# A change to a kernel

A Trainium2 kernel in Tile for eight cores. Each change is traced through the code before it is run; then its result is given, and at the end why.

## The inputs

From the reference program:

~~~python
D_MODEL = 1024
BATCH = 1
SEQ = 512
DEPTH = 1
DEC_BATCH = 1
DEC_SEQ = 512
PAST_LEN = 128
HEAD_DIM = 64
MIX_WIDTH = D_MODEL
A_WIDTH = MIX_WIDTH // 2
B_WIDTH = MIX_WIDTH - A_WIDTH
A_HEADS = A_WIDTH // HEAD_DIM
A_KV_HEADS = A_HEADS // 4
A_GROUP = A_HEADS // A_KV_HEADS
B_HEADS = B_WIDTH // HEAD_DIM
Q_BLOCK = 128
GRID_W = 64
WIN_ROWS = 8
WIN_COLS = 16
ROPE_THETA = 10000.0
ROPE_AXIS_DIM = HEAD_DIM // 2
D_FF = 4 * D_MODEL
EPS = 1e-6
IN_COLS = A_WIDTH + 2 * A_KV_HEADS * HEAD_DIM + 3 * B_WIDTH
kernel_name = "hybrid_gqa_axialrope_natten_encoder"
_drawn_inputs = setup_float32
def setup_float32(seed: int = 0) -> dict:
    key = jax.random.key(0)
    ks = jax.random.split(key, 16)
    f32 = jnp.float32
    def gain(k, shape):
        return (1.0 + 0.02 * jax.random.normal(k, shape)).astype(f32)
    def weight(k, shape, fan_in):
        return (jax.random.normal(k, shape) * fan_in ** -0.5).astype(f32)
    return {
        "x_prompt": jax.random.normal(ks[0], (BATCH, SEQ, D_MODEL), f32),
        "x_sample": jax.random.normal(ks[1], (DEC_BATCH, DEC_SEQ, D_MODEL), f32),
        "norm_attn_g": gain(ks[2], (DEPTH, D_MODEL)),
        "w_in": weight(ks[3], (DEPTH, D_MODEL, IN_COLS), D_MODEL),
        "q_norm_g": gain(ks[4], (DEPTH, HEAD_DIM)),
        "k_norm_g": gain(ks[5], (DEPTH, HEAD_DIM)),
        "nat_rel_bias": (0.1 * jax.random.normal(ks[6], (DEPTH, B_HEADS, 2 * WIN_ROWS - 1, 2 * WIN_COLS - 1))).astype(f32),
        "out_norm_a_g": gain(ks[7], (DEPTH, A_WIDTH)),
        "out_norm_b_g": gain(ks[8], (DEPTH, B_WIDTH)),
        "w_out": weight(ks[9], (DEPTH, MIX_WIDTH, D_MODEL), MIX_WIDTH),
        "norm_mlp_g": gain(ks[10], (DEPTH, D_MODEL)),
        "w_up": weight(ks[11], (DEPTH, D_MODEL, D_FF), D_MODEL),
        "w_down": weight(ks[12], (DEPTH, D_FF, D_MODEL), D_FF),
        "final_norm_g": gain(ks[13], (D_MODEL,)),
    }
def setup_float32(seed=0):
    import zlib
    import numpy as np
    out = dict(_drawn_inputs(seed))
    spreads = {}
    factors = {'q_norm_g': 5.538,
     'k_norm_g': 4.674,
     'out_norm_a_g': 5.317,
     'out_norm_b_g': 5.513,
     'norm_mlp_g': 3.856,
     'final_norm_g': 2.729}
    for name, (base, spread) in spreads.items():
        noise = np.random.default_rng([zlib.crc32(name.encode()), seed]).standard_normal(out[name].shape)
        drawn = base * np.exp(spread * noise) if base else spread * noise
        out[name] = __import__('jax').numpy.asarray(drawn.astype(out[name].dtype))
    for name, factor in factors.items():
        out[name] = (out[name] * factor).astype(out[name].dtype)
    return out
def setup_inputs():
    return {k: jnp.asarray(v).astype(jnp.bfloat16) for k, v in setup_float32(0).items()}
~~~

## The kernel

This version passes the check below.

~~~python
from contextlib import ExitStack
import numpy as np
import concourse.bass as bass
from concourse import mybir
BF = mybir.dt.bfloat16
FH = mybir.dt.float16
F32 = mybir.dt.float32
ACTF = mybir.ActivationFunctionType
OP = mybir.AluOpType
AX = mybir.AxisListType
EPS = 1e-6
BIG = 1e30
GROUPS = [list(range(8))]
def input_shard_spec():
    eight = ("core_a", "core_b", "hbm")
    return {
        "nat_rel_bias": (None, eight, None, None),
        "w_up": (None, None, eight),
        "w_down": (None, eight, None),
    }
def _tables():
    p = np.arange(128)
    pos = np.zeros((128, 4, 2))
    for j in range(4):
        n = j * 128 + p
        pos[:, j, 0] = (n % 64) // 8
        pos[:, j, 1] = (n // 64) * 8 + n % 8
    fr = 10000.0 ** (-np.arange(16, dtype=np.float32) / 16)
    ang = pos[:, :, :, None] * fr
    cos = np.concatenate([np.cos(ang)] * 2, axis=2).reshape(128, 4, 64)
    sin = np.concatenate([-np.sin(ang), np.sin(ang)], axis=2).reshape(128, 4, 64)
    ident = np.eye(128)
    rev = ident[::-1]
    same = (p[:, None] // 4 == p[None, :] // 4) / 1024
    q = 127 - p
    qc = (q // 64) * 8 + q % 8
    delta = np.arange(32)[None, :] - qc[:, None] - 8
    ok = (delta >= -8) & (delta <= 7)
    mask = np.where(ok, 0.0, -1.0)[:, None, :].repeat(8, axis=1).reshape(128, 256)
    a = np.concatenate([ident, cos.reshape(128, 256), sin.reshape(128, 256), mask, rev, same], axis=1)
    return np.ascontiguousarray(a.astype(np.float16))
def kernel(tc, ins, outs):
    nc = tc.nc
    T, V, S, G, SP = nc.tensor, nc.vector, nc.scalar, nc.gpsimd, nc.sync
    consts = nc.inline_tensor(_tables(), name="consts")
    relpad = nc.dram_tensor("relpad", [1, 512], BF)
    relexp = nc.dram_tensor("relexp", [16, 15, 32], BF)
    zeros = nc.inline_tensor(np.zeros((1, 64), np.uint16), name="zeros")[:, :].bitcast(BF)
    with (tc.sbuf_pool(name="sb", bufs=1) as sb, tc.sbuf_pool(name="wk", bufs=2) as wk,
          tc.psum_pool(name="ps", bufs=4) as psp):
        def ps(shape, dt=F32, tag="mm"):
            return psp.tile(shape, dt, tag=tag, name="ps_" + tag)
        def t(shape, dt, name):
            return sb.tile(shape, dt, name=name)
        hT = [t([128, 8, 8, 64], BF, f"hT{s}") for s in range(2)]
        rsT = t([8, 2, 128], F32, "rsT")
        xgT = [t([128, 8, 8, 64], BF, f"xgT{s}") for s in range(2)]
        Y = [t([128, 2, 4, 64], BF, f"Y{s}") for s in range(2)]
        pieces = (((0, 2), (2, 2)), ((0, 2), (2, 1), (3, 1)))
        mo = [[t([64 * n, 8, 256], BF, f"mo{s}{b}") for b, n in pieces[s]] for s in range(2)]
        go = [[t([64 * n, 8, 256], BF, f"go{s}{b}") for b, n in pieces[s]] for s in range(2)]
        cst = t([128, 256 * 3 + 128 * 3], FH, "cst")
        gin_b = t([128, 8], BF, "gin_b")
        graw = t([128, 2, 64], BF, "graw")
        x = t([128, 1024], BF, "x")
        w = t([128, 8, 3, 2, 64], BF, "w")
        trev = t([128, 8, 32], BF, "trev")
        wo = t([128, 8, 1024], BF, "wo")
        wu = t([128, 8, 512], BF, "wu")
        wd = t([128, 4, 1024], BF, "wd")
        go_b = t([128, 8], BF, "go_b")
        gm_b = t([128, 8], BF, "gm_b")
        gf = t([128, 256], BF, "gf")
        win = ins["w_in"][0].rearrange("(p kb) c -> p kb c", kb=8)
        SP.dma_start(out=cst[:], in_=consts[:, :])
        G.dma_start(out=graw[:, 0], in_=bass.AP(ins["q_norm_g"], 0, [[0, 128], [1, 64]]))
        G.dma_start(out=graw[:, 1], in_=bass.AP(ins["k_norm_g"], 0, [[0, 128], [1, 64]]))
        G.dma_start(out=gin_b[:], in_=ins["norm_attn_g"].rearrange("o (p kb) -> p (o kb)", kb=8))
        pid = nc.partition_id()
        for s, nm in ((0, "x_prompt"), (1, "x_sample")):
            src = ins[nm].rearrange("o (r c) f -> (o r) c f", r=8)[:, bass.ds(pid * 8, 8), :]
            (S if s else SP).dma_start(out=x[s * 64:(s + 1) * 64, :], in_=src)
        S.preload_act_table_set("natural_log_exp_and_others")
        def load_w(cols):
            for m, b, lo, width in cols:
                idx = pid // 4 if width == 128 else pid
                SP.dma_start(out=w[:, :, m, b, :], in_=win[:, :, lo:lo + width][:, :, bass.ds(idx * 64, 64)])
        load_w(((0, 0, 0, 512), (1, 0, 512, 128), (0, 1, 768, 512), (1, 1, 1280, 512)))
        G.dma_start(out=relpad[:, 0:8], in_=zeros[:, 0:8])
        G.dma_start(out=relpad[:, 473:512], in_=zeros[:, 0:39])
        G.dma_start(out=relpad[:, 8:473], in_=ins["nat_rel_bias"].rearrange("o h a b -> (o h) (a b)"))
        def late_loads(after):
            for tile, src in ((wo[:, 0:4, :], ins["w_out"][0, 0:512, :].rearrange("(r dh) o -> r dh o", dh=4)),
                              (wo[:, 4:8, :], ins["w_out"][0, 512:1024, :].rearrange("(r dh) o -> r dh o", dh=4)),
                              (wu[:], ins["w_up"][0].rearrange("(kb p) c -> p kb c", p=128)),
                              (wd[:], ins["w_down"][0].rearrange("(kb p) c -> p kb c", p=128))):
                G.tensor_copy(out=tile[0:1, 0, 0:1], in_=after)
                SP.dma_start(out=tile, in_=src)
            for m, nm in ((0, "out_norm_a_g"), (1, "out_norm_b_g")):
                G.dma_start(out=go_b[:, m * 4:m * 4 + 4], in_=ins[nm].rearrange("o (r dh) -> r (o dh)", dh=4))
            G.dma_start(out=gm_b[:], in_=ins["norm_mlp_g"].rearrange("o (kb p) -> p (o kb)", p=128), allow_slow_non_contiguous=True)
            G.dma_start(out=gf[:], in_=bass.AP(ins["final_norm_g"], 0, [[0, 32], [256, 4], [1, 256]]))
        gqk = t([128, 2, 2, 2, 16], BF, "gqk")
        def const_tile(val, name):
            c = t([128, 1], F32, name)
            V.memset(c[:], val)
            return c
        eps = const_tile(EPS, "eps")
        zero = const_tile(0.0, "zero")
        ones = t([128, 128], BF, "ones")
        V.memset(ones[:], 1.0 / 512)
        warm = t([128, 512], BF, "warm")
        V.memset(warm[:], 0.0)
        identb = t([128, 128], BF, "identb")
        identh = cst[:, 0:128]
        identf = t([128, 128], F32, "identf")
        cosc = cst[:, 128:384].rearrange("p (j d) -> p j d", j=4)
        sinc = cst[:, 384:640].rearrange("p (j d) -> p j d", j=4)
        revb = t([128, 128], BF, "revb")
        same = t([128, 128], F32, "same")
        mask = t([128, 256], F32, "mask")
        tabC = t([128, 4, 2, 64], FH, "tabC")
        tabS = t([128, 4, 2, 64], FH, "tabS")
        kz = [[t([128, 512], FH, f"kz{m}{s}") for s in range(2)] for m in range(2)]
        bias_e = t([128, 2, 2, 8, 8], BF, "bias_e")
        def rstd(out, ss, scale=1.0):
            S.activation(out, ss, ACTF.Ln, bias=eps[0:ss.shape[0]], scale=scale)
            S.activation(out, out, ACTF.Exp, bias=zero[0:ss.shape[0]], scale=-0.5)
        cc_ctx = tc.collective(replica_groups=GROUPS, sems=26,
                               shared_outs=[a[:] for a in hT + [rsT] + xgT + Y + mo[0] + mo[1] + go[0] + go[1]])
        with cc_ctx as cc:
            sems = iter(cc.sems)
            def send(out, in_, **kw):
                sem = next(sems)
                inc = cc.remote_dma_broadcast_einops(out, in_, remote_sem=sem, **kw)
                cc.wait_inc(sem, inc, acquire=[out])
            junk = t([128, 1024], BF, "junk")
            ss0 = t([128, 1], F32, "ss0")
            rs0 = t([128, 1], F32, "rs0")
            rsmine = t([1, 2, 2, 64], F32, "rsmine")
            hmine = t([128, 8, 2, 64], BF, "hmine")
            wf = t([128, 8, 3, 2, 64], FH, "wf")
            bias_s = t([128, 8, 32], BF, "bias_s")
            ginq = t([128, 8], BF, "ginq")
            E = mybir.EngineType
            order = ExitStack()
            order.enter_context(tc.manual_schedule(engines={E.PE, E.DVE, E.Activation, E.SP, E.Pool}))
            if True:
                V.tensor_copy(out=identb[:], in_=identh)
                V.tensor_copy(out=identf[:], in_=identh)
                def warmup(n):
                    wps = ps([128, 512])
                    for _ in range(n):
                        T.matmul(wps[:], lhsT=warm[:, 0:128], rhs=warm[:], start=True, stop=True)
                def fold(cols):
                    for m, b in cols:
                        src = w[:, :, m, b, :]
                        g_ = ginq if (m, b) == (0, 1) else gin_b
                        if m < 2 and b == 0:
                            for h in range(2):
                                V.tensor_tensor(out=wf[:, :, m, 0, h * 32:h * 32 + 32].rearrange("p k (a f) -> p k a f", a=2),
                                                in0=src.rearrange("p k (a h f) -> p k h a f", a=2, h=2)[:, :, h],
                                                in1=g_[:].unsqueeze(2).unsqueeze(3).to_broadcast([128, 8, 2, 16]), op=OP.mult)
                        else:
                            (G if m == 2 else V).tensor_tensor(out=wf[:, :, m, b, :], in0=src, in1=g_[:].unsqueeze(2).to_broadcast([128, 8, 64]), op=OP.mult)
                V.tensor_scalar(ginq[:], gin_b[:], 0.125, None, OP.mult)
                warmup(8)
                tps = ps([128, 8, 128], BF, "ax")
                for kb in range(8):
                    T.transpose(tps[:, kb, :], x[:, kb::8], identb[:])
                for kh in range(2):
                    o_ = hmine[:, kh * 4:kh * 4 + 4].rearrange("p k s t -> p (k s t)")
                    i_ = tps[:, kh * 4:kh * 4 + 4, :].rearrange("p k t -> p (k t)")
                    if kh:
                        S.copy(o_, i_)
                    else:
                        V.tensor_copy(out=o_, in_=i_)
                S.activation(junk[:], x[:], ACTF.Square, accum_out=ss0[:])
                for kh in range(2):
                    send(hT[0][:, kh * 4:kh * 4 + 4], hmine[:, kh * 4:kh * 4 + 4, 0, :], repeat="R p k t -> S p k R t")
                rstd(rs0[:], ss0[:], 1.0 / 1024)
                fold(((0, 0), (1, 0), (0, 1), (1, 1)))
                warmup(6)
                rps = ps([1, 128], F32, "ax")
                T.matmul(rps[:], lhsT=rs0[:], rhs=identf[:], start=True, stop=True)
                V.tensor_copy(out=rsmine[:], in_=rps[:].rearrange("p (s t) -> p s t", s=2).unsqueeze(2).to_broadcast([1, 2, 2, 64]))
                V.tensor_copy(out=w[0:1, 0, 2, :, 0:1], in_=rsmine[:, :, 0, 0:1])
                load_w(((2, 0, 640, 128), (2, 1, 1792, 512)))
                send(rsT[:], rsmine[:].rearrange("p s d t -> p s (d t)"), repeat="R p s t -> S (R p) s t")
                for kh in range(2):
                    send(hT[1][:, kh * 4:kh * 4 + 4], hmine[:, kh * 4:kh * 4 + 4, 1, :], repeat="R p k t -> S p k R t")
                G.dma_start(out=relexp[:, :, :], in_=bass.AP(relpad, 0, [[1, 16], [31, 15], [1, 32]]))
                for m in range(2):
                    for s in range(2):
                        G.memset(kz[m][s][(1 - m) * 64:(2 - m) * 64, :], 0.0)
                G.memset(bias_e[:], -BIG)
                for m in range(2):
                    V.tensor_scalar(gqk[:, m], graw[:, m].rearrange("p (a h f) -> p h a f", a=2, h=2), 1.0 if m else 0.125, None, OP.mult)
                    gg = gqk[:, m].rearrange("p h a f -> p (h a f)")
                    V.tensor_tensor(out=tabC[:, :, m, :], in0=cosc,
                                    in1=gg.unsqueeze(1).to_broadcast([128, 4, 64]), op=OP.mult)
                    for h in range(2):
                        V.tensor_tensor(out=tabS[:, :, m, h * 32:h * 32 + 32],
                                        in0=sinc[:, :, h * 32:h * 32 + 32],
                                        in1=gg[:, 32 - h * 32:64 - h * 32].unsqueeze(1).to_broadcast([128, 4, 32]), op=OP.mult)
                V.tensor_copy(out=revb[:], in_=cst[:, 896:1024])
                V.tensor_copy(out=same[:], in_=cst[:, 1024:1152])
                V.tensor_scalar(mask[:], cst[:, 640:896], BIG, None, OP.mult)
            for i2 in range(2):
                SP.dma_start(out=trev[i2 * 64:(i2 + 1) * 64], in_=bass.AP(relexp, 8 * 480 * i2, [[32, 8], [480, 8], [1, 256]]))
            late_loads(hT[0][0:1, 4, 0, 0:1])
            yt = [[t([128, 4, 64], BF, f"yt{s}{a}") for a in range(2)] for s in range(2)]
            yT = [[t([64, 512], BF, f"yT{s}{a}") for a in range(2)] for s in range(2)]
            qk = [t([128, 4, 2, 2, 64], FH, f"qk{s}") for s in range(2)]
            vv = [t([128, 4, 2, 66], BF, f"vv{s}") for s in range(2)]
            for s in range(2):
                G.memset(vv[s][:, :, :, 64:66], 1.0)
            qT = [t([128, 512], FH, f"qT{s}") for s in range(2)]
            qTe = [t([128, 2, 64], FH, f"qTe{s}") for s in range(2)]
            rsc = t([128, 2, 4], F32, "rsc")
            def run(g, n=100):
                for _ in range(n):
                    if next(g, 1) == 1:
                        return False
                return True
            pj = {}
            def part(s, j, lo, hi, c0, c1):
                if (s, j) not in pj:
                    pj[s, j] = ps([128, 512])
                for kb in range(lo, hi):
                    T.matmul(pj[s, j][:, c0:c1], lhsT=hT[s][:, kb, 2 * j:2 * j + 2, :].rearrange("p R t -> p (R t)"),
                             rhs=wf[:, kb].rearrange("p a b d -> p (a b d)")[:, c0:c1], start=kb == 0, stop=kb == 7)
            def evac_qk(s, j):
                S.activation(qk[s][:, j].rearrange("p a b d -> p (a b d)"), pj[s, j][:, 0:256], ACTF.Copy, scale=rsc[:, s, j:j + 1])
            def project0():
                for j in range(4):
                    part(0, j, 0, 4, 0, 256)
                rp = ps([128, 2, 8], F32, "ax")
                for s in range(2):
                    T.matmul(rp[:, s, :], lhsT=rsT[:, s, :], rhs=identf[0:8, 0:8], start=True, stop=True)
                for o in range(2):
                    V.tensor_copy(out=rsc[o * 64:o * 64 + 64], in_=rp[o * 64:o * 64 + 64, :, o::2])
                for j in range(4):
                    part(0, j, 4, 8, 0, 256)
                    evac_qk(0, j)
                yield
            def project1():
                for j in range(4):
                    part(1, j, 0, 4, 0, 256)
                    if j == 3:
                        yield
                    part(1, j, 4, 8, 0, 256)
                    yield
                    evac_qk(1, j)
                    yield
            def project_v(s):
                p = ps([128, 4, 2, 64])
                for j in range(4):
                    for kb in range(8):
                        T.matmul(p[:, j].rearrange("p a d -> p (a d)"), lhsT=hT[s][:, kb, 2 * j:2 * j + 2, :].rearrange("p R t -> p (R t)"),
                                 rhs=wf[:, kb, 2].rearrange("p b d -> p (b d)"), start=kb == 0, stop=kb == 7)
                    yield
                if s:
                    V.tensor_tensor(out=vv[s][:, :, :, 0:64], in0=p[:], in1=rsc[:, s].unsqueeze(2).unsqueeze(3).to_broadcast([128, 4, 2, 64]), op=OP.mult)
                else:
                    for j in range(4):
                        S.activation(vv[s][:, j, :, 0:64], p[:, j], ACTF.Copy, scale=rsc[:, s, j:j + 1])
                yield
            def rope(s):
                e = G if s else V
                h = []
                for jp in range(2):
                    js = slice(2 * jp, 2 * jp + 2)
                    xa = qk[s][:, js, :, 0, :]
                    sq = wk.tile([128, 2, 2, 64], BF, name="sq")
                    t1 = wk.tile([128, 2, 2, 64], FH, name="t1")
                    t2 = wk.tile([128, 2, 2, 64], FH, name="t2")
                    rr = wk.tile([128, 2, 2], F32, name="rr")
                    h.append((xa, sq, t1, t2, rr))
                    e.tensor_tensor(out=sq[:], in0=xa, in1=xa, op=OP.mult)
                    if not s:
                        V.tensor_reduce(out=rr[:], in_=sq[:], axis=AX.X, op=OP.add)
                        rstd(rr[:], rr[:], 1.0 / 64)
                    e.tensor_tensor(out=t1[:], in0=xa, in1=tabC[:, js], op=OP.mult)
                    for hf in range(2):
                        (G if jp else e).tensor_tensor(out=t2[:, :, :, hf * 32:hf * 32 + 32], in0=xa[:, :, :, 32 - hf * 32:64 - hf * 32],
                                        in1=tabS[:, js, :, hf * 32:hf * 32 + 32], op=OP.mult)
                    if s:
                        yield
                for xa, sq, t1, t2, rr in h:
                    if s:
                        V.tensor_reduce(out=rr[:], in_=sq[:], axis=AX.X, op=OP.add)
                        rstd(rr[:], rr[:], 1.0 / 64)
                    e.tensor_tensor(out=t1[:], in0=t1[:], in1=t2[:], op=OP.add)
                    if s:
                        yield
                    e.tensor_tensor(out=xa, in0=t1[:], in1=rr[:].unsqueeze(3).to_broadcast([128, 2, 2, 64]), op=OP.mult)
                yield
                pq = ps([128, 4, 128], FH, "ax")
                pk = ps([128, 4, 128], FH, "ax")
                for jj in ((0, 1), (2, 3)):
                    c_ = slice(jj[0] * 128, jj[0] * 128 + 256)
                    for j in jj:
                        T.transpose(pk[:, j, :], qk[s][:, j, 1].rearrange("p b d -> p (b d)"), identh)
                    for j in jj:
                        T.transpose(pq[:, j, :], qk[s][:, j, 0].rearrange("p b d -> p (b d)"), identh)
                    if s == 0:
                        S.copy(kz[0][s][0:64, c_], pk[0:64].rearrange("p j t -> p (j t)")[:, c_])
                        V.tensor_copy(out=qT[s][:, c_], in_=pq[:].rearrange("p j t -> p (j t)")[:, c_])
                        yield
                if s:
                    S.copy(kz[0][s][0:64, :], pk[0:64].rearrange("p j t -> p (j t)"))
                    yield
                    V.tensor_copy(out=qT[s][:], in_=pq[:].rearrange("p j t -> p (j t)"))
                    yield
                S.copy(kz[1][s][64:128, :], pk[64:128].rearrange("p j t -> p (j t)"))
                V.tensor_copy(out=qTe[s][:], in_=pq[:].rearrange("p j (b t) -> p (j b) t", b=2)[:, ::7, :])
                yield
            def bias_tables():
                G.tensor_tensor(out=bias_s[:].rearrange("p a b -> p (a b)"), in0=trev[:].rearrange("p a b -> p (a b)"),
                                in1=mask[:], op=OP.add)
                for lo in range(2):
                    half = 1 - lo
                    for blk in range(2):
                        G.tensor_copy(out=bias_e[half * 64:half * 64 + 64, lo, blk], in_=trev[half * 64:half * 64 + 64, :, 8 + blk * 8:16 + blk * 8])
            class Unit:
                def __init__(u, s, a, i):
                    u.s, u.a, u.i = s, a, i
                def scores(u):
                    s, i = u.s, u.i
                    p = u.p = ps([128, 2, 256])
                    if u.a:
                        T.matmul(p[:].rearrange("p a k -> p (a k)"), lhsT=qT[s][:, i * 128:(i + 1) * 128], rhs=kz[0][s][:], start=True, stop=True)
                        return
                    for jj in range(2):
                        j = i * 2 + jj
                        if j < 3:
                            brhs = bias_s[:].rearrange("p r (b c) -> p b r c", c=8)
                            q_ = qT[s][:, 64 + 128 * j:192 + 128 * j]
                            k_ = kz[1][s][:, 128 * j:128 * j + 256]
                        else:
                            brhs = bias_e[:].rearrange("p l b r c -> p (l b r c)")
                            q_ = qTe[s][:].rearrange("p a b -> p (a b)")
                            k_ = kz[1][s][:].rearrange("p (a b) -> p a b", b=128)[:, ::3, :]
                        T.matmul(p[:, jj, :], lhsT=revb[:], rhs=brhs, start=True, stop=False)
                        T.matmul(p[:, jj, :], lhsT=q_, rhs=k_, start=False, stop=True)
                def softmax(u):
                    p = u.p
                    u.P = wk.tile([128, 512], FH, name="P", tag="P", bufs=4)
                    nm = wk.tile([128, 2], F32, name="nm", tag="nm", bufs=4)
                    if u.a:
                        V.tensor_reduce(out=nm[:, 0:1], in_=p[:].rearrange("p a k -> p (a k)"), axis=AX.X, op=OP.max, negate=True)
                        S.activation(u.P[:], p[:].rearrange("p a k -> p (a k)"), ACTF.Exp, bias=nm[:, 0:1])
                        return
                    V.tensor_reduce(out=nm[:], in_=p[:], axis=AX.X, op=OP.max, negate=True)
                    for jj in range(2):
                        S.activation(u.P[:, jj * 256:jj * 256 + 256], p[:, jj, :], ACTF.Exp, bias=nm[:, jj:jj + 1])
                def transpose(u, act):
                    pt = ps([128, 4, 128], FH, "ax")
                    for k in range(4):
                        T.transpose(pt[:, k, :], u.P[:, k * 128:(k + 1) * 128], identh)
                    u.PT = wk.tile([128, 4, 128], FH, name="PT", tag="PT", bufs=3)
                    if act:
                        S.copy(u.PT[:], pt[:])
                    else:
                        V.tensor_copy(out=u.PT[:], in_=pt[:])
                def values(u):
                    s, i, PT = u.s, u.i, u.PT
                    y = ps([128, 2, 66], F32, "ax")
                    rc = wk.tile([128, 2], F32, name="rc", tag="rc", bufs=4)
                    if u.a:
                        for kt in range(4):
                            T.matmul(y[:, 0, 0:65], lhsT=PT[:, kt, :], rhs=vv[s][:, kt, 0, 0:65], start=kt == 0, stop=kt == 3)
                        V.reciprocal(rc[:, 0:1], y[:, 0, 64:65])
                        V.tensor_scalar(yt[s][0][:, i, :], y[:, 0, 0:64], rc[:, 0:1], None, OP.mult)
                        return
                    for jj in range(2):
                        j = i * 2 + jj
                        kts = (j, j + 1) if j < 3 else (0, 3)
                        for k in range(2):
                            T.matmul(y[:, jj, 0:65], lhsT=PT[:, jj * 2 + k, :], rhs=vv[s][:, kts[k], 1, 0:65], start=k == 0, stop=k == 1)
                    V.reciprocal(rc[:], y[:, :, 64])
                    V.tensor_tensor(out=yt[s][1][:, 2 * i:2 * i + 2, :], in0=y[:, :, 0:64],
                                    in1=rc[:].unsqueeze(2).to_broadcast([128, 2, 64]), op=OP.mult)
            def ship(s, m):
                yp = ps([64, 512], BF, "ax")
                for i in range(4):
                    if m == 0:
                        o_ = yp[:, i * 128:(i + 1) * 128]
                    elif i < 3:
                        o_ = yp[:, 64 + 128 * i:192 + 128 * i]
                    else:
                        o_ = yp[:].rearrange("p (a b) -> p a b", b=64)[:, ::7, :]
                    T.transpose(o_, yt[s][m][:, i, :], identb[:])
                S.copy(yT[s][m][:], yp[:])
                send(Y[s][:, m], yT[s][m][:].rearrange("p (S t) -> p S t", S=8),
                     rearrange="R (dl dh) S t -> S (R dl) dh t", sizes=dict(dh=4))
            def units(s):
                return [Unit(s, True, i) for i in range(4)] + [Unit(s, False, i) for i in range(2)]
            x1mine = [t([128, 8, 64], BF, f"x1mine{s}") for s in range(2)]
            x1r = [[t([64 * n, 256], BF, f"x1r{s}{b}") for b, n in pieces[s]] for s in range(2)]
            r2 = [t([128, len(pieces[s])], F32, f"r2{s}") for s in range(2)]
            acc = [t([128, len(pieces[s])], F32, f"acc{s}") for s in range(2)]
            for s in range(2):
                G.memset(acc[s][:], 0.0)
            def wout(s):
                sq = wk.tile([128, 2, 4, 64], BF, name="sqy", bufs=1)
                Yn = wk.tile([128, 2, 4, 64], BF, name="Yn")
                for m in range(2):
                    V.tensor_tensor(out=sq[:, m], in0=Y[s][:, m], in1=Y[s][:, m], op=OP.mult)
                    G.tensor_tensor(out=Yn[:, m], in0=Y[s][:, m], in1=go_b[:, m * 4:m * 4 + 4].unsqueeze(2).to_broadcast([128, 4, 64]), op=OP.mult)
                    yield
                p = ps([128, 2, 64], F32, "ax")
                for m in range(2):
                    for dh in range(4):
                        T.matmul(p[:, m, :], lhsT=ones[:], rhs=sq[:, m, dh, :], start=dh == 0, stop=dh == 3)
                rb = wk.tile([128, 2, 64], F32, name="rb")
                rstd(rb[:], p[:])
                yield
                for m in range(2):
                    V.tensor_tensor(out=Yn[:, m], in0=Yn[:, m], in1=rb[:, m].unsqueeze(1).to_broadcast([128, 4, 64]), op=OP.mult)
                yield
                xg = wk.tile([128, 8, 64], BF, name="xg")
                for oh in range(2):
                    p = ps([128, 4, 64])
                    for o4 in range(4):
                        ob = oh * 4 + o4
                        T.matmul(p[:, o4, :], lhsT=x[:, ob * 128:(ob + 1) * 128], rhs=identb[:, s * 64:s * 64 + 64], start=True, stop=False)
                        for k in range(8):
                            T.matmul(p[:, o4, :], lhsT=wo[:, k, ob * 128:(ob + 1) * 128], rhs=Yn[:, k // 4, k % 4, :], start=False, stop=k == 7)
                    sl = slice(oh * 4, oh * 4 + 4)
                    V.tensor_tensor(out=xg[:, sl], in0=p[:], in1=gm_b[:, sl].unsqueeze(2).to_broadcast([128, 4, 64]), op=OP.mult)
                    S.copy(x1mine[s][:, sl], p[:])
                    send(xgT[s][:, sl], xg[:, sl, :], repeat="R p k t -> S p k R t")
                    yield
            def row_sums(a):
                n = a.shape[0]
                p = ps([n, a.shape[1]], F32, "ax")
                T.matmul(p[:], lhsT=same[0:n, 0:n], rhs=a, start=True, stop=True)
                return p
            def residual(s):
                p = ps([64, 8, 128], BF, "ax")
                for kb in range(8):
                    T.transpose(p[:, kb, :], x1mine[s][:, kb, :], identb[:])
                x1n = wk.tile([64, 1024], BF, name="x1n", bufs=1)
                S.copy(x1n[:], p[:].rearrange("p k f -> p (k f)"))
                for i, (b, n) in enumerate(pieces[s]):
                    SP.dma_start(out=x1r[s][i][:], in_=x1n[b * 16:(b + n) * 16, :])
                yield
                for i, (b, n) in enumerate(pieces[s]):
                    S.activation(junk[0:64 * n, 0:256], x1r[s][i][:], ACTF.Square, accum_out=acc[s][0:64 * n, i:i + 1])
                yield
                p = row_sums(acc[s][:])
                V.tensor_scalar(r2[s][:], p[:], EPS, None, OP.add)
                V.reciprocal(r2[s][:], r2[s][:])
                yield
            uT = [t([128, 4, 4, 8, 16], BF, f"uT{s}") for s in range(2)]
            def up(s):
                for f in range(4):
                    p = ps([128, 512])
                    for kb in range(8):
                        T.matmul(p[:], lhsT=wu[:, kb, f * 128:(f + 1) * 128], rhs=xgT[s][:, kb].rearrange("p R t -> p (R t)"), start=kb == 0, stop=kb == 7)
                    r = wk.tile([128, 512], F32, name="relu", tag="relu", bufs=2)
                    S.activation(r[:], p[:], ACTF.Relu)
                    if s == 0:
                        yield
                    rv = r[:].rearrange("p (R b t) -> p R b t", R=8, b=4)
                    V.tensor_tensor(out=uT[s][:, f].rearrange("p b R t -> p R b t"), in0=rv, in1=rv, op=OP.mult)
                    yield
            def down(s):
                for b in range(4):
                    dn = wk.tile([128, 4, 256], BF, name="dn", bufs=3)
                    for q in range(2):
                        p = ps([128, 512])
                        for f in range(4):
                            T.matmul(p[:], lhsT=uT[s][:, f, b].rearrange("p R t -> p (R t)"),
                                     rhs=wd[:, f, q * 512:(q + 1) * 512], start=f == 0, stop=f == 3)
                        o_ = dn[:, q * 2:q * 2 + 2, :].rearrange("p a n -> p (a n)")
                        if q or (s == 1 and b >= 2):
                            S.copy(o_, p[:])
                        else:
                            V.tensor_copy(out=o_, in_=p[:])
                    i = [k for k, (lo, n) in enumerate(pieces[s]) if lo <= b][-1]
                    lo = (b - pieces[s][i][0]) * 64
                    send(mo[s][i][lo:lo + 64, :, :], dn[:], rearrange="R (S t) q n -> S (t q) R n", sizes=dict(t=16))
                    yield
            def finish(s, i):
                b, n = pieces[s][i]
                P = 64 * n
                x2 = wk.tile([128, 256], F32, name="x2")
                if (s, i) == (1, 0):
                    dsum = wk.tile([128, 256], F32, name="dsum")
                    V.tensor_reduce(out=dsum[:], in_=mo[s][i][:].rearrange("p R n -> p n R"), axis=AX.X, op=OP.add)
                    tot = dsum[:]
                elif s == 0:
                    h4 = wk.tile([128, 4, 256], F32, name="h4", bufs=1)
                    dsum = wk.tile([128, 256], F32, name="dsum")
                    G.tensor_tensor(out=h4[:], in0=mo[s][i][:, 0:4], in1=mo[s][i][:, 4:8], op=OP.add)
                    G.tensor_tensor(out=h4[:, 0:2], in0=h4[:, 0:2], in1=h4[:, 2:4], op=OP.add)
                    G.tensor_tensor(out=dsum[:], in0=h4[:, 0], in1=h4[:, 1], op=OP.add)
                    tot = dsum[:]
                else:
                    p = ps([P, 256], F32, "ax")
                    for R in range(8):
                        T.matmul(p[:], lhsT=identb[0:P, 0:P], rhs=mo[s][i][:, R, :], start=R == 0, stop=R == 7)
                    tot = p[:]
                if s == 0:
                    yield
                V.scalar_tensor_tensor(x2[0:P], tot, r2[s][0:P, i:i + 1], x1r[s][i][:], OP.mult, OP.add)
                ac = wk.tile([128, 1], F32, name="acc2")
                if s:
                    V.tensor_tensor_reduce(junk[0:P, 0:256], x2[0:P], x2[0:P], 1.0, 0.0, OP.mult, OP.add, accum_out=ac[0:P])
                else:
                    S.activation(junk[0:P, 0:256], x2[0:P], ACTF.Square, accum_out=ac[0:P])
                yield
                pr = row_sums(ac[0:P])
                r3 = wk.tile([128, 1], F32, name="r3")
                rstd(r3[0:P], pr[:])
                fo = t([P, 256], BF, f"fo{s}{b}")
                V.scalar_tensor_tensor(fo[:], x2[0:P], r3[0:P], gf[0:P], OP.mult, OP.mult)
                send(go[s][i][:], fo[:], repeat="R p n -> S p R n")
                yield
                dst = outs[s][0].rearrange("(r R c) (q n) -> r (c q) R n", r=8, R=8, q=4)
                for r in range(2 * n):
                    (S if (s, i) == (1, 2) and r % 2 else SP).dma_start(out=dst[b * 2 + r], in_=go[s][i][r * 32:r * 32 + 32])
                yield
            p0, p1, r0, r1 = project0(), project1(), rope(0), rope(1)
            w0, w1 = wout(0), wout(1)
            u0, u1 = up(0), up(1)
            d0, d1 = down(0), down(1)
            n0, n1 = residual(0), residual(1)
            f = {(s, i): finish(s, i) for s in range(2) for i in range(len(pieces[s]))}
            def seq(*gs):
                for g in gs:
                    run(g, 1)
            def go_(*gs):
                return [lambda g=g: run(g, 1) for g in gs]
            v0, v1 = project_v(0), project_v(1)
            run(p0)
            run(r0, 1)
            seq(p1, p1, p1, p1, p1, p1)
            run(r0, 1)
            run(p1, 1)
            run(r0)
            fold(((2, 0), (2, 1)))
            a, b = units(0), units(1)
            fill = {0: (p1, p1, r1, r1), 1: (v0, v0), 2: (v0, v0, v0), 3: (r1,), 4: (r1,), 5: (r1,), 8: (r1,)}
            for k in range(-1, 9):
                if k < 5:
                    a[k + 1].scores()
                if k in (5, 6):
                    run(v1, 1)
                if 0 <= k - 2 < 6:
                    a[k - 2].transpose(k in (3, 4, 7))
                if 0 <= k < 6:
                    a[k].softmax()
                if k == 0:
                    bias_tables()
                if k == 7:
                    ship(0, 0)
                seq(*fill.get(k, ()))
                if k >= 3:
                    a[k - 3].values()
            ship(0, 1)
            run(r1, 1)
            b[0].scores()
            b[0].softmax()
            run(r1, 1)
            b[1].scores()
            run(v1, 2)
            run(w0, 3)
            b[1].softmax()
            b[0].transpose(True)
            b[2].scores()
            warmup(1)
            run(w0, 1)
            run(v1)
            b[2].softmax()
            run(w0)
            b[1].transpose(True)
            b[0].values()
            b[3].scores()
            b[3].softmax()
            b[2].transpose(False)
            b[1].values()
            b[4].scores()
            b[4].softmax()
            b[3].transpose(True)
            b[2].values()
            b[5].scores()
            b[5].softmax()
            run(n0, 1)
            run(u0, 1)
            b[4].transpose(False)
            b[3].values()
            run(u0, 2)
            b[5].transpose(False)
            b[4].values()
            ship(1, 0)
            run(u0, 2)
            b[5].values()
            run(u0, 2)
            run(n0, 1)
            ship(1, 1)
            run(u0, 1)
            seq(w1, d0, n0, w1, w1, d0, w1, w1, w1, f[0, 0], d0, d0, f[0, 0])
            seq(u1, f[0, 1], f[0, 0], u1, f[0, 1], u1, f[0, 0], f[0, 1], u1, n1)
            seq(d1, f[0, 1], d1, n1, n1, d1, f[1, 0], d1, f[1, 1], f[1, 0])
            seq(f[1, 2], f[1, 1], f[1, 0], f[1, 2], f[1, 1], f[1, 2])
            order.close()
~~~

## The check

Each version is built for the chip and then run in the instruction-level simulator with its race detector on. The run must end, and the outputs must be finite and agree with the reference within bounds. A version can fail by a data race, a semaphore race, a deadlock, NaN or inf, wrong values, a read of memory that it has not written, or a refusal by the build. The simulator fills memory that was never written with NaN and refuses most reads of bytes that still belong to an earlier tile. Tile gives a tile its slot at its first write; tiles of one tag take their slots in the order in which the code first writes them, while other ready work may be reordered; a deadlock over slots is found when the kernel is built. The race detector takes semaphore waits and drains, with what follows from them, as order. Queue order serves between TensorE's matmuls and transposes, except in the row-tile case below; on another engine it does not order a compute instruction's write after an earlier compute instruction's read, whatever the distance. It also counts as data races, when nothing orders them, two engines on one PSUM bank and 32-partition quadrant, reads included; two matmuls from different row tiles of one tiling mode into one bank and quadrant; and two Pool instructions in which different Q7 cores both read or both write the same 16 partitions, the cores being counted from each operand's start partition. A wait on an engine's compute instruction covers its earlier compute instructions. Most reads of SBUF or PSUM bytes last written under another tensor's name are refused, padding included.

## Change 1, to the kernel above

~~~diff
--- before.py
+++ after.py
@@ -461,11 +461,12 @@
                     for kb in range(8):
                         T.matmul(p[:], lhsT=wu[:, kb, f * 128:(f + 1) * 128], rhs=xgT[s][:, kb].rearrange("p R t -> p (R t)"), start=kb == 0, stop=kb == 7)
                     r = wk.tile([128, 512], F32, name="relu", tag="relu", bufs=2)
-                    S.activation(r[:], p[:], ACTF.Relu)
-                    if s == 0:
-                        yield
-                    rv = r[:].rearrange("p (R b t) -> p R b t", R=8, b=4)
-                    V.tensor_tensor(out=uT[s][:, f].rearrange("p b R t -> p R b t"), in0=rv, in1=rv, op=OP.mult)
+                    pv, rv = (a_[:].rearrange("p (R b t) -> p b R t", R=8, b=4) for a_ in (p, r))
+                    for b_ in (slice(0, 2), slice(2, 4)) if f == 3 else (slice(0, 4),):
+                        S.activation(rv[:, b_], pv[:, b_], ACTF.Relu)
+                        if s == 0 and f < 3:
+                            yield
+                        V.tensor_tensor(out=uT[s][:, f, b_], in0=rv[:, b_], in1=rv[:, b_], op=OP.mult)
                     yield
             def down(s):
                 for b in range(4):
@@ -599,12 +600,10 @@
             ship(1, 0)
             run(u0, 2)
             b[5].values()
-            run(u0, 2)
-            run(n0, 1)
+            run(u0, 1)
             ship(1, 1)
-            run(u0, 1)
-            seq(w1, d0, n0, w1, w1, d0, w1, w1, w1, f[0, 0], d0, d0, f[0, 0])
-            seq(u1, f[0, 1], f[0, 0], u1, f[0, 1], u1, f[0, 0], f[0, 1], u1, n1)
-            seq(d1, f[0, 1], d1, n1, n1, d1, f[1, 0], d1, f[1, 1], f[1, 0])
+            seq(w1, d0, n0, w1, d0, w1, n0, w1, w1, f[0, 0], d0, n1, d0, f[0, 0])
+            seq(u1, f[0, 1], f[0, 0], u1, u1, f[0, 1], u1, n1, f[0, 0])
+            seq(d1, f[0, 1], n1, d1, f[0, 1], d1, f[1, 0], d1, f[1, 1], f[1, 0])
             seq(f[1, 2], f[1, 1], f[1, 0], f[1, 2], f[1, 1], f[1, 2])
             order.close()
~~~

### Trace

1. Hunks in order.
 - Hunk 1, `up(s)`: ReLU reads PSUM tile `p` (tag "mm") and writes `r` (tag "relu", two slots) through views ordered `p b R t`. For `f == 3` the ReLU and square run in two halves of `b`. The inner `yield` now needs `s == 0 and f < 3`. The square writes `uT[s][:, f, b_]`.
 - Hunk 2a: `run(u0, 2)` and `run(n0, 1)` before `ship(1, 1)` become `run(u0, 1)`, and `run(u0, 1)` after it goes.
 - Hunk 2b: three `seq` lines are reordered, moving the steps of `w1, d0, n0, n1, f[0,0], f[0,1], u1, d1`. These touch `xgT`, `x1mine`, `x1r`, `uT`, `mo`, `go` and the iterator over 26 collective semaphores.

2. Operands of hunk 1. `p` and `r` are both [128,512] F32. The rearrange gives strides R=64, b=16, t=1, so `pv` and `rv` are [128,4,8,16]. For `f < 3` the only slice is `slice(0,4)`. For `f == 3`, `slice(0,2)` gives [128,2,8,16].
 `uT[s]` is [128,4,4,8,16], and `uT[s][:, f, b_]` has the same [128,2,8,16] shape in b, R, t order. The old form permuted the output to `p R b t` against input `p R b t`, so the values map alike. ScalarE reading PSUM and writing F32 to SBUF is allowed, as is the VectorE product SBUF to SBUF in BF. Each element of `rv` is written before the product on the same slice reads it, and Tile tracks that dependency. The `for b_ in (…) if f == 3 else (…)` header parses. No fault here.

3. PSUM in hunk 1. For `f == 3` ScalarE reads the bank of `p` twice, after the matmul chain has finished. VectorE reads only `r`, never `p`. Two engines therefore do not meet on that bank, and the "relu" tag keeps one tile per `f`. This closes.

4. Yields of `up(0)` after the change. For f = 0, 1, 2 each trip yields once inside the `b_` loop, before the product, and once after it. For f = 3 the inner yield is off and one yield follows both halves. That makes 2+2+2+1 = 7 steps. `up(1)` has 4.

5. Does the schedule take seven steps of `u0`? The lines naming it are `run(u0, 1)` after `run(n0, 1)`; `run(u0, 2)` after `b[3].values()`; `run(u0, 2)` after `ship(1, 0)`; and the new `run(u0, 1)` before `ship(1, 1)`. The total is 1+2+2+1 = 6. None of the `seq` lines contains `u0`.
 By hand: step 1 is the f=0 matmuls and ReLU. Step 2 is the f=0 square. Step 3 is the f=1 ReLU, step 4 the f=1 square, step 5 the f=2 ReLU, step 6 the f=2 square, stopping at the outer yield. Step 7, which would run the whole of f=3, is never taken.
 The old count was 1+2+2+2+1 = 8 against 8 yields, so the old constants agree with this reading. The final `run(u0, 1)` was the one that wrote the f=3 square.

6. Consequence. `uT[0][:, 3]` has no other writer: the only statement that writes `uT[s]` is the product in `up(s)`. `uT` comes from pool `sb` by its own name, so its slot exists after the f=0 write, but the bytes of f=3 stay as they began.
 In `down(0)` the reading line is `T.matmul(p[:], lhsT=uT[s][:, f, b]…, start=f == 0, stop=f == 3)`, with f running 0..3. The first trip (b=0, q=0) already reads `uT[0][:, 3, 0]`, which was never written. This is the first `d0` in the first `seq`. Trips b=1..3 repeat it on `uT[0][:, 3, b]`.

7. Steps of `w1`. `wout` yields twice in its first `m` loop, once after `rstd`, once after the second `m` loop, and once for each `oh`: 2+1+1+2 = 6. The new first `seq` is `w1, d0, n0, w1, d0, w1, n0, w1, w1, f[0,0], d0, n1, d0, f[0,0]`, with `w1` at places 1, 4, 6, 8 and 9, five times. The old line held it six times: 1, 4, 5, 7, 8, 9. No later line holds `w1`.
 Five steps end after `oh = 0`. `oh = 1` is lost, and with it `S.copy(x1mine[s][:, sl], p[:])` and `send(xgT[s][:, sl], …)` for blocks 4..7 of stream 1. The send carries its own `cc.wait_inc`, so the wait goes with it and nobody waits for a missing increment. All eight cores run the same code, so this does not hang by an unmatched wait. 25 of the 26 semaphores are then taken. Whether the builder minds an unused one is not in the printed lines.

8. Consequences of step 7. `residual(1)` transposes `x1mine[1][:, kb, :]` for kb 0..7; for kb 4..7 nothing has written it. Its first step is `n1` in the first `seq`, after the third `d0`. `up(1)` then reads `xgT[1][:, 4..7]`, which no core has sent. Both are again reads of bytes never written.

9. The remaining generators.
 - `n0`: 1 early + 2 = 3 of 3. `d0`: 4 of 4. `u1`: 4 of 4.
 - `n1`: one in each of the three lines, 3 of 3. `d1`: 4 of 4.
 - `f[0,0]`: 2+2 = 4 of 4. `f[0,1]`: 2 in the second line and 2 in the third, 4 of 4.
 - `f[1,0]`: 2+1 = 3 of 3. `f[1,1]`: 1+2 = 3 of 3. `f[1,2]`: 3 of 3.

 Within these, `f[0,0]` first runs after three `d0`, which cover b=0, 1 and 2, so `mo[0][0]` (b=0,1) is sent beforehand. Its use of `r2[0]` comes after `n0` has ended. `f[1,0]` runs after `n1` has ended and after two `d1`. These orders close.

10. Form of the failure. `uT[0][:, 3]` is in the matmul's contraction, so the never-written bytes enter every output of `down(0)` and would reach `x2` and the output as NaN if the run went on. The event that comes first is the read itself, by TensorE, of bytes the kernel has not written. No schedule can supply the writer, because the instruction does not exist.

11. Weighing. Two faults are certain on every schedule: the missing seventh step of `u0`, met at the first `d0`, and the missing sixth step of `w1`, met at `n1` and then `u1`. No race, hang or illegal operand was found before them. The forecast is a refused read of unwritten `uT[0]` bytes in `down(0)`; the nearest alternative is that the same bytes are reported as NaN.

Verdict before the run: it reads memory that it has not written, or goes out of bounds (chance of passing: 2 in 100).

### Result

The version read memory that it had not written, or went out of bounds.

~~~text
concourse.bass_interp.WorkerFailure: Worker process crashed during simulation: 1 (exit code 1), 2 (exit code 1), 3 (exit code 1), 4 (exit code 1), 5 (exit code 1), 7 (exit code 1), 8 (exit code 1)
Worker 1 raised RuntimeError: Attempt to read data for sbuf tensor uT0_305 (id: 88) accessed memory that's uninitialized
(The other workers' errors are in this exception's `raised`, and on stderr.)
~~~

## Trying a fix

Steps 5 and 6 found it: the uninitialized `uT0_305` is `uT[0]`, whose f=3 part needs `u0`'s seventh step. Supply it before the first `d0`, where the shortened `run(u0, 1)` stands. Step 7's slip also needs mending: a sixth `w1` before `n1`.

~~~diff
--- before.py
+++ after.py
@@ -601,7 +601,7 @@
             run(u0, 2)
             b[5].values()
-            run(u0, 1)
+            run(u0, 2)
             ship(1, 1)
-            seq(w1, d0, n0, w1, d0, w1, n0, w1, w1, f[0, 0], d0, n1, d0, f[0, 0])
+            seq(w1, d0, n0, w1, w1, d0, w1, n0, w1, w1, f[0, 0], d0, n1, d0, f[0, 0])
             seq(u1, f[0, 1], f[0, 0], u1, u1, f[0, 1], u1, n1, f[0, 0])
             seq(d1, f[0, 1], n1, d1, f[0, 1], d1, f[1, 0], d1, f[1, 1], f[1, 0])
~~~

`u0` now takes 1+2+2+2 = 7 steps before any `d0`, and `w1` takes 6 before `n1` and `u1`, so `uT[0]`, `x1mine[1]` and `xgT[1]` are whole. All 26 semaphores are used. PSUM tiles stay within one step, and `x2` has a freed slot at each first write. What remains is a slot deadlock or a fault in the split ReLU that the first failure hid; the counts and shapes speak against both. Chance of passing: 92 in 100.

The patched version passed the check.

The run confirms that both resumes together pass; neither of the two added resumes was run alone, and the patched version was not run on a chip. The patch cures the fault and gives up nothing of the split ReLU. By the code the seventh `u0` could also stand after `ship(1, 1)`, before the first `d0` (not run). "PSUM tiles stay within one step" holds for the resumed `up` and `wout`, but `project_v` keeps its `p` over yields.

## Why change 1 failed

The check refuses most reads of bytes that no instruction wrote, and its text lists such a read as a way to fail. The code adds that a generator emits only what its resumes reach. Before the change eight resumes met eight yields of `up(0)`, and six met the six of `wout(1)`, which protected the last blocks of both.

A chip would be harmed: the missing f=3 quarter of the contraction would be whatever SBUF held, so `down(0)` would give wrong values (not run).

The trace in hindsight. Step 5 decided it, by setting seven yields against six resumes; step 6 tied the missing square to the first `d0`. Step 9 miscounts two orders: in the new first `seq`, `f[0, 0]` first runs after two `d0`, not three, and in the third, `f[1, 0]` first runs after three `d1`, not two. Its conclusions hold all the same, since `mo[0][0]` and `mo[1][0]` each need only b=0 and b=1.

The result leaves the lost `oh = 1` of steps 7 and 8 unreported, since `uT[0]` is read earlier; the count of five `w1` against six yields stands from the code, and the patched version has six. Step 7 left open whether the builder minds an unused semaphore. It does not refuse one: change 1 took 25 of the 26, and its failure came during simulation, after the build. Step 10's choice between a refused read and NaN is settled by the message: the read was refused.

To carry over. When a change removes or guards a `yield` in a hand-scheduled generator, or reorders its resumes, count yields against resumes for every generator touched, since a short count silently drops the last instructions.
